# A change to a kernel

A Trainium2 kernel in raw Bass. Each change is traced through the code before it is run; then its result is given, and at the end why.

## The inputs

From the reference program:

~~~python
D_MODEL = 1024
BATCH = 1
SEQ = 2048
DEPTH = 1
DEC_BATCH = 1
DEC_SEQ = 64
PAST_LEN = 1024
CHUNK = 64
N_BRANCH = 4
W_BR = D_MODEL // 2
GMLP_CHUNK = 128
GMLP_HEADS = 4
GMLP_HD = W_BR // GMLP_HEADS
CONV_K = 31
POOL_WINDOWS = (2, 4, 8, 16)
POOL_GROUPS = len(POOL_WINDOWS)
POOL_GD = W_BR // POOL_GROUPS
POOL_STATE = max(POOL_WINDOWS) - 1
SHORT_K = 3
N_PARTS = 12
N_IN = N_PARTS * W_BR + N_BRANCH * D_MODEL
SPLITS = tuple(W_BR * i for i in range(1, N_PARTS + 1))
EPS = 1e-6
kernel_name = 'hybrid_gated_branch_streaming_step'
_drawn_inputs = setup_inputs
def setup_inputs(seed: int = 0) -> dict:
    key = jax.random.key(seed)
    ks = jax.random.split(key, 22)
    n = jax.random.normal
    f32 = jnp.float32
    return {
        'x_prompt': n(ks[0], (BATCH, SEQ, D_MODEL), f32),
        'x_sample': n(ks[1], (DEC_BATCH, DEC_SEQ, D_MODEL), f32),
        'state_conformer_conv': 0.5 * n(ks[2], (DEPTH, DEC_BATCH, CONV_K - 1, W_BR), f32),
        'state_pool': n(ks[3], (DEPTH, DEC_BATCH, POOL_STATE, W_BR), f32),
        'state_short_conv': 0.5 * n(ks[4], (DEPTH, DEC_BATCH, SHORT_K - 1, W_BR), f32),
        'g_pre': 1.0 + 0.05 * n(ks[5], (DEPTH, D_MODEL), f32),
        'g_post': 1.0 + 0.05 * n(ks[6], (DEPTH, D_MODEL), f32),
        'w_in': n(ks[7], (DEPTH, D_MODEL, N_IN), f32) * D_MODEL ** -0.5,
        'b_gate': 0.02 * n(ks[8], (DEPTH, N_BRANCH * D_MODEL), f32),
        'ln_v_g': 1.0 + 0.05 * n(ks[9], (DEPTH, W_BR), f32),
        'ln_v_b': 0.02 * n(ks[10], (DEPTH, W_BR), f32),
        'w_s': n(ks[11], (DEPTH, GMLP_HEADS, GMLP_CHUNK, GMLP_CHUNK), f32) * GMLP_CHUNK ** -0.5,
        'b_s': 1.0 + 0.1 * n(ks[12], (DEPTH, GMLP_HEADS, GMLP_CHUNK), f32),
        'conv_b_w': n(ks[13], (DEPTH, CONV_K, W_BR), f32) * CONV_K ** -0.5,
        'conv_b_bias': 0.02 * n(ks[14], (DEPTH, W_BR), f32),
        'ln_b_g': 1.0 + 0.05 * n(ks[15], (DEPTH, W_BR), f32),
        'ln_b_b': 0.02 * n(ks[16], (DEPTH, W_BR), f32),
        'pool_w': n(ks[17], (DEPTH, POOL_GROUPS, POOL_GD, POOL_GD), f32) * POOL_GD ** -0.5,
        'pool_scale': 1.0 + 0.1 * n(ks[18], (DEPTH, W_BR), f32),
        'conv_d_w': n(ks[19], (DEPTH, SHORT_K, W_BR), f32) * SHORT_K ** -0.5,
        'w_branch': n(ks[20], (DEPTH, N_BRANCH, W_BR, D_MODEL), f32) * W_BR ** -0.5,
        'w_out': n(ks[21], (DEPTH, D_MODEL, D_MODEL), f32) * D_MODEL ** -0.5,
    }
def setup_inputs(seed=0):
    import zlib
    import numpy as np
    out = dict(_drawn_inputs(seed))
    spreads = {}
    factors = {'state_short_conv': 8.768,
     'b_gate': 8.0,
     'ln_v_b': 2.725,
     'conv_b_bias': 6.788,
     'ln_b_g': 3.954,
     'ln_b_b': 23.286,
     'state_pool': 3.302,
     'pool_scale': 3.015,
     'b_s': 3.374}
    for name, (base, spread) in spreads.items():
        noise = np.random.default_rng([zlib.crc32(name.encode()), seed]).standard_normal(out[name].shape)
        drawn = base * np.exp(spread * noise) if base else spread * noise
        out[name] = __import__('jax').numpy.asarray(drawn.astype(out[name].dtype))
    for name, factor in factors.items():
        out[name] = (out[name] * factor).astype(out[name].dtype)
    return out
~~~

## The kernel

This version passes the check below. Parts that the changes do not touch are left out, as marked.

~~~python
import concourse.bass as bass
from concourse import mybir
F32 = mybir.dt.float32
F32R = mybir.dt.float32r
ALU = mybir.AluOpType
ACT = mybir.ActivationFunctionType
P = 128
DM = 1024
WB = 512
SEQ = 2048
DEC = 64
KT = DM // P
CT = WB // P
# ... lines 14 to 16 left out
SH = 2
EPS = 1e-6
BLK = 512
TPB = BLK // P
NBLK = SEQ // BLK
WMAX = BLK + DEC
RING = 4
# ... lines 24 to 35 left out
SEVEN = [("M", 4), ("G0", 4), ("D", 8), ("G1", 4), ("G2", 4), ("Z", 2), ("G3", 4)]
PAIRS = [(n, q) for n, c in SEVEN for q in range(c)]
# ... lines 38 to 48 left out
CHUNKS = 8
TOK = 2
N1 = WMAX - TOK * P
SEVEN0 = 2
NH = 2 * NPAIR
NH_ALL = NH + 2 * NB
HW = WB // 2
# ... lines 56 to 107 left out
def is_seven(j):
    return j >= SEVEN0
# ... lines 110 to 118 left out
def chunk_stream():
# ... lines 120 to 123 left out
    for j in range(SEVEN0, NBLK):
# ... lines 125 to 140 left out
        for p, (name, q) in enumerate(PAIRS):
            pair_at[j, p] = len(stream), counted
            g = PAIR_TILE[p]
            srcs = [("main", g, 0), ("sum", p, 1), ("sum", p, 2), ("sum", p, 0), ("main", g, 1), ("sum", p, 3),
# ... lines 145 to 147 left out
            for src in srcs:
                counted += 1
                put(src, ("chunk", counted))
# ... lines 151 to 157 left out
STREAM, STREAM_DONE, PAIR_AT, UNIT_AT = chunk_stream()
NS = len(STREAM)
TURN = (NS - 1) % CHUNKS // 2 + 1
def build(nc, x_t, x_rows, w_main, w_half, w_branch, cols, rows, bs_rows, ws_t, mask_t, pool_w, ident_in,
          st_conv, st_pool, st_short, y_t, y_rows, conv_p, pool_p, short_p, conv_s, pool_s,
          short_s, v_s):
    at = [0]
    def sb(name, shape, dt=F32, addr=None):
        n = 4
        for s in shape[1:]:
            n *= s
        if addr is None:
            addr = at[0]
            at[0] += (n + 31) // 32 * 32
        return nc.alloc_sbuf_tensor_at(name, list(shape), dt, offset=addr).ap()
    at[0] = (nc.sbuf_base + 31) // 32 * 32
    h_hi = sb("h_hi", [P, KT, WMAX], F32R)
    w_far = sb("w_far", [P, RING, 2, DM], F32R, addr=at[0] - KT * WMAX * 4)
# ... lines 176 to 181 stand in the diff
    out1_at = [out_at + CT * WMAX * 4, out_at + 3 * CT * WMAX * 4]
    raw_at = at[0]
    w_raw = [sb(f"w_raw{s}", [P, DM]) for s in range(RING)]
    g_tok = sb("g_tok", [P, DM], addr=raw_at)
    y_g = sb("y_g", [P, TOK, DM], addr=raw_at + DM * 4)
    pair_at = at[0]
    w_pair = [sb(f"w_pair{s}", [P, 2, DM], F32R) for s in range(RING)]
    w_near = sb("w_near", [P, RING, 2, DM], F32R, addr=pair_at)
    w_hi, w_lo = [w[:, 0, :] for w in w_pair], [w[:, 1, :] for w in w_pair]
    chunk = [sb(f"chunk{c}", [P, 2, WB], F32R, addr=pair_at + c * 2 * WB * 4) for c in range(CHUNKS)]
    s_parts = nc.dram_tensor("s_parts", (NPAIR + NB, 2, P, 4, 2, HW), F32).ap()
    split_main = nc.dram_tensor("split_main", (MAIN, P, 2, DM), F32).ap()
# ... lines 194 to 197 left out
    mg_lo, mg_hi = (sb(n, [P, CT, WMAX], F32R, addr=at[0] - o) for n, o in
# ... lines 199 to 201 left out
    a = at[0]
    merged = sb("merged", [P, KT, WMAX])
    yT = sb("yT", [P, KT, WMAX], addr=a)
    y_nat = sb("y_nat", [P, TPB, DM], addr=a)
    g_half = [sb("g_half0", [P, WB], addr=a + TPB * DM * 4)]
    v_n = sb("v_n", [P, BLK // P + 1, WB], addr=a)
# ... lines 208 to 239 left out
    h_row = sb("h_row", [P, WMAX], addr=a)
    sq_y = sb("sq_y", [P, WMAX], addr=a + EL * 4)
    sum_lo = sb("sum_lo", [P, WMAX], F32R, addr=a + EL * 4)
    g_half.append(sb("g_half1", [P, WB], addr=at[0]))
    tmp = sb("tmp", [P, WMAX])
    diag_at = at[0]
    diag_hi = sb("diag_hi", [P, BLK // P + 1, P], F32R)
    sum_hi = sb("sum_hi", [P, WMAX], F32R, addr=at[0] - (BLK // P + 1) * P * 4)
# ... lines 248 to 252 left out
    bs_at = at[0]
# ... lines 254 to 256 left out
    poolw = sb("poolw", [P, CT, P], addr=at[0])
# ... lines 258 to 261 left out
    smp_g, smp_c, smp_d = (sb(f"smp_{n}", [P, CT, w]) for n, w in (("g", CH), ("c", PH), ("d", SH)))
    stats = sb("stats", [P, 8, 6])
    mv = sb("mv", [P, 8, 2])
    msq = sb("msq", [P, 8])
    rstd = sb("rstd", [P, 8])
# ... lines 267 to 273 stand in the diff
        if j == NBLK - 1:
            t_at = [raw_at + n * part for n in range(3)] + [xr_at + n * part for n in (1, 2, 3)] + [diag_at, xr_at]
            t4_late = sb("t4_late", [P, CT, hw], F32R, addr=bs_at)
            assert part <= 2 * (BLK // P + 1) * P * 4
        else:
            t_at = [raw_at + n * part for n in range(4)] + [xr_at + n * part for n in range(4)]
# ... lines 280 to 285 stand in the diff
    side = nc.alloc_psum_tensor("side", [P, 2, 1024], F32).ap()
    sem = nc.alloc_semaphore
    w_landed = [sem(f"w_landed{s}") for s in range(RING)]
    w_hi_done, w_lo_done = sem("w_hi_done"), sem("w_lo_done")
    first_loaded = sem("first_loaded")
    ones_set, xg_hi_done, xg_ready = sem("ones_set"), sem("xg_hi_done"), sem("xg_ready")
    pre_ready, raw_sig_ready = sem("pre_ready"), sem("raw_sig_ready")
    split_stored = [sem(f"split_stored{s}") for s in range(RING)]
    const_loaded, const_ready, halo_zeroed = sem("const_loaded"), sem("const_ready"), sem("halo_zeroed")
    acc_done = sem("acc_done")
    acc_free = [sem(f"acc_free{s}") for s in range(2)]
    side_done, side_free = sem("side_done"), sem("side_free")
    z_sig_ready, sig_used = sem("z_sig_ready"), sem("sig_used")
    cpy_used, ext_used = sem("cpy_used"), sem("ext_used")
    vn_ready, pooled_ready, sums_ready = sem("vn_ready"), sem("pooled_ready"), sem("sums_ready")
    res_ready, merge_ready = sem("res_ready"), sem("merge_ready")
    xs_ready, h_hi_done, h_ready = sem("xs_ready"), sem("h_hi_done"), sem("h_ready")
    h_odd_ready = sem("h_odd_ready")
    sq_ready, sumsq_ready, diag_ready = sem("sq_ready"), sem("sumsq_ready"), sem("diag_ready")
    msq_ready, rstd_ready = sem("msq_ready"), sem("rstd_ready")
    ln_ready, lnsig_ready = sem("ln_ready"), sem("lnsig_ready")
    x_loaded = [sem(f"x_loaded{b}") for b in range(KT // 2)]
    o_done, o_taken = sem("o_done"), sem("o_taken")
    xn_loaded, dec_loaded = [sem(f"xn_loaded{h}") for h in range(2)], sem("dec_loaded")
    xres_loaded, y_ready, y_stored = sem("xres_loaded"), sem("y_ready"), sem("y_stored")
    lnv_loaded = sem("lnv_loaded")
    ln_used = sem("ln_used")
    far_landed = [sem(f"far_landed{s}") for s in range(RING)]
    tok_ready, tok_stored = sem("tok_ready"), sem("tok_stored")
    s_loaded = [sem(f"s_loaded{b}") for b in range(5)]
    s_summed, s_hi_done = sem("s_summed"), sem("s_hi_done")
# ... lines 317 to 323 stand in the diff
        return WMAX if j == NBLK - 1 else BLK
    def tiles(j):
        return [(0, WMAX // 2), (WMAX // 2, WMAX // 2)] if j == NBLK - 1 else [(0, BLK)]
    def n_tok(j):
        return BLK // P + (1 if j == NBLK - 1 else 0)
    def rows_of(t):
        return DEC if t == BLK // P else P
    def accv(s, j):
        if j == NBLK - 1:
            return acc[:, s, :, 0:WMAX // 2]
        return acc[:, s, 0, :]
# ... lines 335 to 341 left out
    def pieces(j, hist):
        out = []
        for t0, n, c0 in segments(j, hist):
            for b, (a0, m) in enumerate(tiles(j)):
                lo, hi = max(t0, a0), min(t0 + n, a0 + m)
                if lo < hi:
                    out.append((lo, hi - lo, c0 + lo - t0, b, lo - a0))
# ... lines 349 to 362 left out
    def half(j):
        return width(j) // 2
    def quarters(j):
        hw = half(j)
        return [zc[c][:, t * hw:(t + 1) * hw] for c in range(2) for t in range(2)]
    def banks(j, p):
        hw = half(j)
        if p >= 0 and PAIRS[p][0] == "D" and PAIRS[p][1] % 2:
            return [side[:, n // 2, n % 2 * 512:n % 2 * 512 + hw] for n in range(4)]
        return [acc[:, n // 2, n % 2, 0:hw] for n in range(4)]
# ... lines 373 to 375 left out
        return side[:, m % 2, :].rearrange("p (a n) -> p a n", a=2)[:, :, 0:WMAX // 2]
    def gp(j, p):
        return p if j == SEVEN0 else NPAIR + NB + p
    def chunk_no(j, p):
        return PAIR_AT[j, p][1]
# ... lines 381 to 386 stand in the diff
        if p < 0:
            return sum(sigs_of(*pair) for pair in PAIRS) + NB + p
        n = sum(sigs_of(*pair) for pair in PAIRS[:p])
        return n if j == SEVEN0 else n + NB + sum(sigs_of(*pair) for pair in PAIRS)
# ... lines 391 to 403 left out
    def rows_view(a, t0, n):
        return a[t0 * P:(t0 + n) * P, :].rearrange("(t p) c -> p t c", p=P)
    def out_bank(j, n):
        if n < CT:
            return acc[:, n // 2, n % 2, :]
        k = SIDE["P", j + 1] if j < NBLK - 1 else 0
        return side[:, (k + n // 2) % 2, n % 2 * 512:n % 2 * 512 + 512]
    def x_home(j):
        return xr if j == 0 else h_x
# ... lines 413 to 425 left out
    def _(sp):
# ... lines 427 to 430 left out
        def split_store(u, dst, n):
            sp.wait_ge(w_lo_done, u + 1)
            sp.dma_start(dst, f(w_pair[u % RING])[:, :, 0:n]).then_inc(split_stored[u % RING], 16)
        def s_load(h):
# ... lines 435 to 439 left out
            if h == NH:
                sp.wait_ge(xs_ready, KT * (SEVEN0 + 1))
# ... lines 442 to 467 left out
        for u, (name, r) in enumerate(units):
# ... lines 469 to 482 left out
            if u == RING - 1:
                for dst, src in [(bs_bc[:, :, :], bs_rows.partition_broadcast(P)),
                                 (ws[:, :, :], ws_t), (tmp[:, 0:P], mask_t), (poolw[:, :, :], pool_w),
                                 (smp_g[:, :, :], st_conv), (smp_c[:, :, :], st_pool), (smp_d[:, :, :], st_short)]:
                    sp.dma_start(dst, src).then_inc(const_loaded, 16)
# ... lines 488 to 497 left out
        def load_chunk(n):
            if n < CHUNKS:
                sp.wait_ge(acc_done, SEVEN0 * UPB + SEVEN_AT - RING + n // 2 + 1)
            else:
                of, count = STREAM_DONE[n - CHUNKS]
                sp.wait_ge(acc_done if of == "unit" else chunk_done, count)
            sp.dma_start(f(chunk[n % CHUNKS]), chunk_source(*STREAM[n])).then_inc(chunk_landed[n % CHUNKS], 16)
# ... lines 505 to 526 left out
        for m in (0, 1, 4, 2, 5, 3, 6, 7):
            if m < RING:
                slot = (m + TURN) % RING
                sp.wait_ge(chunk_done, last_chunk(slot))
                sp.dma_start(f(w_near)[:, slot, :, :], split_rows(MAIN0["O"] + m)).then_inc(w_landed[slot], 16)
            else:
                sp.wait_ge(chunk_done, chunk_no(NBLK - 1, NPAIR - 1) + 6)
                sp.dma_start(f(w_far)[:, m - RING, :, :], split_rows(MAIN0["O"] + m)).then_inc(far_landed[m - RING], 16)
# ... lines 535 to 540 left out
    def _(pool):
        def lo(u, n):
            pool.wait_ge(w_hi_done, u + 1)
            s = u % RING
            pool.tensor_tensor(w_lo[s][:, 0:n], w_raw[s][:, 0:n], f(w_hi[s])[:, 0:n],
                               ALU.subtract).then_inc(w_lo_done, 1)
        def tick(u):
            if u + AHEAD < UPB:
                lo(u + AHEAD, unit_tiles(u + AHEAD) * P)
# ... lines 550 to 588 left out
        def h_part(j, k):
            pool.wait_ge(h_hi_done, j * KT + k + 1)
            if is_seven(j):
                pool.wait_ge(t_summed, 4 * (j - SEVEN0) + (2 if k < CT else 4))
            w = width(j)
# ... lines 594 to 604 stand in the diff
                    power(TPB)
                if (name, r) in (("G2", 9), ("G3", 3)):
                    power(TPB + 1)
                if name == "O":
                    h_part(1, r)
                sum_steps(u)
        for j in range(1, NBLK):
            last = j == NBLK - 1
            if is_seven(j):
                if j == SEVEN0:
                    pool.wait_ge(acc_done, SEVEN0 * UPB)
# ... lines 616 to 618 left out
                if j == SEVEN0:
# ... lines 620 to 644 left out
    def _(act):
# ... lines 646 to 649 left out
        def tick(j, u, r, like):
            if j or isinstance(u, int) and u + AHEAD >= UPB:
                return
            s = (r + AHEAD) % RING
            n = unit_tiles(like + AHEAD) * P
            if not isinstance(u, int) or u >= 1:
                act.wait_ge(acc_done, u)
            stored = (u - r) * (16 // RING) + (r + AHEAD) // RING * 16
            if not isinstance(u, int) or stored:
                act.wait_ge(split_stored[s], stored)
            act.wait_ge(w_landed[s], (u - r) * (16 // RING) + ((r + AHEAD) // RING + 1) * 16)
            act.activation(w_hi[s][:, 0:n], w_raw[s][:, 0:n], ACT.Copy).then_inc(w_hi_done, 1)
# ... lines 662 to 669 left out
        def t_cast(j, t):
            act.wait_ge(t_summed, 4 * (j - SEVEN0) + (1, 3, 2, 4).index(t) + 1)
            act.activation(t_hi[j, t][:, :, :], t_sum[j, t][:, :, :], ACT.Copy).then_inc(t_hi_done, 1)
        def copy_p1(j, p):
            if p == 0:
                act.wait_ge(sig_used, 64 * j + 8)
            if -NB < p < 0 or p > 0 and PAIRS[p - 1][0] in "MDZ":
                act.wait_ge(pair_used, 2 * gp(j, p))
            elif p or j > SEVEN0:
                act.wait_ge(pair_sig, sigs_before(j, p))
            act.wait_ge(chunk_done, chunk_no(j, p) + 1)
            act.activation(quarters(j)[3], banks(j, p)[0], ACT.Copy).then_inc(p1_copied, 1)
        def ln_sigmoid(j, c):
            act.wait_ge(ln_ready, j * CT + c + 1)
            if c >= 2:
                act.wait_ge(ln_used, CT * (j - SEVEN0) + c - 1)
            act.activation(ext[c % 2][:, 0:width(j)], cb[:, c, 0:width(j)], ACT.Sigmoid,
                           bias=c1("ln_b", c), scale=c1("ln_g", c)).then_inc(lnsig_ready, 1)
        def seven_pairs(j):
            w = width(j)
            for p, (name, q) in enumerate(PAIRS):
# ... lines 691 to 696 left out
                if (name, q) == ("G0", 0) and j == NBLK - 1:
                    act.activation(t4_late[:, :, :], f(t_hi[j, 4])[:, :, :], ACT.Copy).then_inc(t_hi_done, 1)
                if name == "M" or name == "D" and q % 2:
                    act.wait_ge(pair_summed, 6 * gp(j, p) + 6)
                    act.activation(sig[0][:, 0:w], zc[1][:, 0:w], ACT.Sigmoid).then_inc(pair_sig, 1)
                elif name != "D":
                    for t in range(2):
                        bias = 0.0 if name == "Z" else c1("b_gate", BRANCHES[GATED[name][0]] * KT + gate_unit(p, t))
                        if p:
                            act.wait_ge(pair_used, 2 * gp(j, p) - 1 + t)
                        act.wait_ge(pair_summed, 6 * gp(j, p) + 5 + t)
# ... lines 708 to 722 left out
        def load_x_rows(j, h):
            act.dma_start(x_half[h][:, :, :], rows_view(x_rows, j * TPB + 2 * h, 2)).then_inc(xn_loaded[h], 16)
            if h and j == NBLK - 2:
                for n in range(4):
                    act.dma_start(x_dec[n][0:DEC, :], x_rows[SEQ:SEQ + DEC, n * HW:(n + 1) * HW]).then_inc(dec_loaded, 16)
# ... lines 728 to 737 left out
        def h_part(j, k):
            act.wait_ge(xs_ready, j * KT + k + 1)
            w = width(j)
            act.activation(h_hi[:, k, 0:w], x_home(j)[:, k, 0:w], ACT.Copy).then_inc(h_hi_done, 1)
        for dst, src in [(col[:, :], cols), (ident[:, :], ident_in)]:
            act.dma_start(dst, src).then_inc(first_loaded, 16)
# ... lines 744 to 760 left out
        for j in range(NBLK):
# ... lines 762 to 764 left out
            for c in range(NB if seven_b(j) else 0):
                p = c - NB
                copy_p1(j, p)
                act.wait_ge(pair_summed, 6 * gp(j, p) + 5)
                act.activation(sig[0][:, 0:width(j)], zc[0][:, 0:width(j)], ACT.Sigmoid).then_inc(pair_sig, 1)
            if seven_b(j):
                act.wait_ge(pair_used, 2 * gp(j, 0))
                for dst, src in [(lnv_g_bc, rows[0:WB]), (lnv_b_bc, rows[WB:2 * WB])]:
                    act.dma_start(dst, src.partition_broadcast(P)).then_inc(lnv_loaded, 16)
# ... lines 774 to 778 left out
            for r in range(0 if seven_b(j) else 8):
                u = u0 + r
                tick(j, u, r, u)
                if j == 0 and r < EARLY:
                    done(u)
                    act.activation(raw(u), acc[:, r % 2, 0, :], ACT.Copy).then_inc(acc_free[r % 2], 1)
# ... lines 785 to 798 left out
            for r in range(4):
# ... lines 800 to 802 left out
                if last and r == 3:
                    act.activation(v_smp[0:DEC, :], acc[0:DEC, 1, 0, :], ACT.Copy).then_inc(acc_free[1], 1)
# ... lines 805 to 905 left out
            if last:
# ... lines 907 to 910 left out
                act.dma_start(g_tok[:, :], rows[2 * WB:2 * WB + DM].partition_broadcast(P)).then_inc(xres_loaded, 16)
                act.wait_ge(states_ready, 1)
                for dst, src in [(conv_p, halo_g), (pool_p, halo_c), (short_p, halo_d),
                                 (conv_s, smp_g), (pool_s, smp_c), (short_s, smp_d)]:
                    act.dma_start(dst, src[:, :, :]).then_inc(states_stored, 16)
# ... lines 916 to 951 left out
    def _(dve):
        msqs = [0]
        def rstd_sum(j, k, half=False):
# ... lines 955 to 964 left out
        def rstd_diag(j, half=False, split=True):
# ... lines 966 to 978 left out
        def rstd_rows(j, k, half=False, split=True):
# ... lines 980 to 1004 left out
        def t_low(j, t, casts):
            dve.wait_ge(t_hi_done, 4 * (j - SEVEN0) + casts)
            dve.tensor_tensor(t_lo[j, t][:, :, :], t_sum[j, t][:, :, :], f(t_hi[j, t])[:, :, :],
                               ALU.subtract).then_inc(t_lo_done, 1)
        def t_sums(j):
            hw = half(j)
# ... lines 1011 to 1022 left out
        def y_part(n):
# ... lines 1024 to 1028 left out
            dve.tensor_tensor(x, x, y, ALU.add).then_inc(y_ready, 1)
        def ready_at(s, half):
            dve.wait_ge(acc_free[s], half + 1)
        def result(j, buf, c, semaphore=None, before=None):
            w = width(j)
            hi = out_hi[buf][:, bass.ds(c, 1), 0:w].rearrange("p o w -> p (o w)")
            lo = out_lo[buf][:, bass.ds(c, 1), 0:w].rearrange("p o w -> p (o w)")
# ... lines 1036 to 1040 left out
            dve.tensor_tensor(lo, tmp[:, 0:w], f(hi), ALU.subtract).then_inc(res_ready, 1)
        def conv_step(j, t):
            dve.drain()
            for c in range(CT):
                for t0, n, c0 in segments(j, CH):
                    src = glu[:, c, bass.ds(c0 - CH + t, n)]
                    dst = cb[:, c, t0:t0 + n]
# ... lines 1048 to 1056 left out
        def w_low(u):
# ... lines 1058 to 1066 left out
        for k in range(1, KT):
            dve.wait_ge(sq_ready, k + 1)
            dve.drain()
            dve.tensor_tensor(sq_x[:, 0:BLK], merged[:, 0, 0:BLK] if k == 1 else sq_x[:, 0:BLK],
                              merged[:, k, 0:BLK], ALU.add)
# ... lines 1072 to 1082 left out
        def h_odd(k):
            dve.wait_ge(h_hi_done, k + 1)
            dve.tensor_tensor(h_lo[:, k, 0:BLK], xr[:, k, 0:BLK], f(h_hi)[:, k, 0:BLK],
# ... lines 1086 to 1091 left out
        for j in range(NBLK):
            last = j == NBLK - 1
            ub = j * UPB
            w = width(j)
            dve.wait_ge(acc_done, ub + (0 if seven_b(j) else 2))
            dve.drain()
# ... lines 1098 to 1125 stand in the diff
                        dve.drain().then_inc(acc_free[s], NB)
                if p == NPAIR - 1:
# ... lines 1128 to 1133 stand in the diff
                dve.wait_ge(pair_sig, sigs_before(j, p) + 1)
                dve.drain()
                for t0, n, c0 in segments(j, CH):
                    dve.tensor_tensor(glu[:, c, c0:c0 + n], zc[1][:, t0:t0 + n], sig[0][:, t0:t0 + n], ALU.mult)
                dve.drain().then_inc(pair_used, 2)
# ... lines 1139 to 1196 left out
            dve.tensor_scalar(msq[:, 0:TPB], mv[:, 0:TPB, 1], EPS, None, ALU.add).then_inc(msq_ready, 1)
# ... lines 1198 to 1206 left out
            if last:
# ... lines 1208 to 1212 left out
                dve.tensor_scalar(msq[0:DEC, 0:1], mv[0:DEC, TPB, 1:2], EPS, None, ALU.add).then_inc(msq_ready, 1)
# ... lines 1214 to 1222 left out
            def pool_chunk(c):
# ... lines 1224 to 1227 left out
                for s in range(c + 1):
                    d = 1 << s
                    lo = 2 * d - 1
                    dst = bufs[s % 2]
# ... lines 1232 to 1352 left out
            def merge(ph, start, end, conv_at=None, after=(), before=()):
# ... lines 1354 to 1356 left out
                def body(i):
                    for r in range(2):
                        m = i * 2 + r
                        half = i * 2 + (u0 // 2 + r)
                        ready_at(0, half)
                        dve.wait_ge(acc_done, i * 4 + (u0 + 2 * r + 2))
                        dst = merged[:, bass.ds(m, 1), 0:w].rearrange("p o w -> p (o w)")
# ... lines 1364 to 1393 left out
            def seven_merge(p, t):
                name, q = PAIRS[p]
                m = gate_unit(p, t)
                dve.wait_ge(chunk_done, chunk_no(j, p) + 8 + t)
# ... lines 1398 to 1501 left out
            def split_merged(m):
                b, c = m // CT, m % CT
                src, hi, lo = merged[:, m, 0:w], merged_hi[b][:, c, 0:w], merged_lo[b][:, c, 0:w]
                dve.tensor_copy(hi, src)
                dve.drain()
                dve.tensor_tensor(lo, src, f(hi), ALU.subtract).then_inc(merge_ready, 1)
            if not is_seven(j):
                merge(0, 0, 4, conv_at=6)
            def body_d(i, par):
# ... lines 1511 to 1515 left out
                half = u // 2 + 2 * i
# ... lines 1517 to 1523 left out
                for tap in range(3):
                    for t0, m, c0 in segments(j, SH):
                        src, dst = e[:, c0 - SH + tap:c0 - SH + tap + m], tmp[:, t0:t0 + m]
# ... lines 1527 to 1558 left out
            def seven_d(i):
# ... lines 1560 to 1569 left out
                for tap in range(3):
                    for t0, m, c0 in segments(j, SH):
                        src, dst = e[:, c0 - SH + tap:c0 - SH + tap + m], tmp[:, t0:t0 + m]
# ... lines 1573 to 1665 left out
        def y_pair(m, job):
# ... lines 1667 to 1669 left out
            dve.tensor_tensor(x_end[:, m:m + 2, :], x_end[:, m:m + 2, :], yT[:, m:m + 2, 0:N1],
                              ALU.add).then_inc(y_ready, 1)
        def tok_half(t, hf):
            dve.wait_ge(acc_done, NU + 2 * t + hf + 1)
            dve.bn_stats(stats[:, 2 * t + hf, :], acc[:, t, hf, :])
            if hf:
# ... lines 1676 to 1680 left out
                dve.tensor_scalar(msq[:, 0:1], msq[:, 0:1], EPS, None, ALU.add).then_inc(msq_ready, 1)
# ... lines 1682 to 1684 left out
        def tok_end(t):
            dve.wait_ge(rstd_ready, msqs[0])
            dve.drain()
            for hf in range(2):
                s = slice(hf * WB, (hf + 1) * WB)
                dve.scalar_tensor_tensor(y_g[:, t, s], y_g[:, t, s], rstd[:, 0:1], x_tok[:, t, s],
                                         ALU.mult, ALU.add).then_inc(tok_ready, 1)
        j = NBLK - 1
        k = SIDE["Y", NBLK]
        rstd_rows(j, k, half=True)
# ... lines 1695 to 1709 left out
    def _(pe):
        def landed(n):
            pe.wait_ge(chunk_landed[n % CHUNKS], 16 * (n // CHUNKS) + 16)
# ... lines 1713 to 1717 left out
        def run_unit(j, u, half, r, rhs_hi, rhs_lo, nk, per_k=None):
            s, slot = r % 2, r % RING
            if not isinstance(half, int) or half >= 1:
                pe.wait_ge(acc_free[s], half)
# ... lines 1722 to 1807 left out
        def early_unit(u):
# ... lines 1809 to 1812 left out
            for k in range(KT):
# ... lines 1814 to 1819 left out
                for n, (wt, mv_) in enumerate([(w_hi, xg_hi), (w_hi, xg_lo), (w_lo, xg_hi)]):
                    ins = pe.matmul(acc[:, s, 0, 0:BLK], wt[slot][:, k * P:(k + 1) * P], mv_(k),
                                    start=(k == 0 and n == 0), stop=(k == KT - 1 and n == 2))
            ins.then_inc(acc_done, 1)
        for j in range(NBLK):
            last = j == NBLK - 1
            w = width(j)
# ... lines 1827 to 1834 stand in the diff
                summed = STREAM[n][0] == "sum"
                for k in range(CT):
                    for c, (w_part, r_part) in enumerate(((0, 0), (0, 1), (1, 0))):
                        at_half = w_part * HW + k % 2 * P
                        w_k = wt[:, k // 2, at_half:at_half + P] if summed else wt[:, w_part, k * P:(k + 1) * P]
                        ins = pe.matmul(bank, w_k, rhs[r_part][:, k, :],
                                        start=(k == 0 and c == 0), stop=(k == CT - 1 and c == 2))
                ins.then_inc(chunk_done, 1)
            def b_pairs():
                for c in range(NB):
                    p = c - NB
                    n, g, bank = PAIR_AT[j, p][0], gp(j, p), banks(j, p)
# ... lines 1847 to 1849 left out
                    else:
                        pe.wait_ge(pair_summed, 6 * g - 2)
                    product(n, h11, bank[0])
                    if c == 0:
                        pe.wait_ge(t_lo_done, 4 * (j - SEVEN0) + 4)
                    else:
                        pe.wait_ge(pair_summed, 6 * g - 1)
                    product(n + 1, tt[2], bank[1])
                    if c == 0:
                        pe.wait_ge(acc_free[1], ub // 2)
                    else:
                        pe.wait_ge(pair_summed, 6 * g)
# ... lines 1862 to 1865 left out
                    pe.wait_ge(p1_copied, g + 1)
                    product(n + 4, h21, bank[0])
                    pe.wait_ge(pair_summed, 6 * g + 1)
                    product(n + 5, h22, bank[1])
                    pe.wait_ge(pair_summed, 6 * g + 2)
# ... lines 1871 to 1948 left out
            def gated(ph, start, end, job=None):
                b = OUTBUF[ph]
                def body(i, u, half):
                    for r in (0, 2):
# ... lines 1953 to 1955 left out
                        run_unit(j, u + r + 1, half + r // 2, r + 1, out_hi[b], out_lo[b], CT)
# ... lines 1957 to 1962 left out
            def branch_unit(n, b, m):
                landed(n)
                wt = chunk[n % CHUNKS]
                for k in range(CT):
                    for c, (w_part, rhs) in enumerate(((0, out_hi[b]), (0, out_lo[b]), (1, out_hi[b]))):
                        for t, (t0, m_) in enumerate(tiles(j)):
                            ins = pe.matmul(side[:, m % 2, t * 512:t * 512 + m_], wt[:, w_part, k * P:(k + 1) * P],
                                            rhs[:, k, t0:t0 + m_],
                                            start=(k == 0 and c == 0), stop=(k == CT - 1 and c == 2))
                ins.then_inc(chunk_done, 1)
            def l_job(k, n):
                slot_free(k)
                pe.wait_ge(sums_ready, n)
                for t0, m in side_pieces(j):
                    for c, part in enumerate((sum_hi, sum_lo)):
                        ins = pe.matmul(side[:, k % 2, t0:t0 + m], ones[:, :], part[:, t0:t0 + m],
                                        start=(c == 0), stop=(c == 1))
                ins.then_inc(side_done, 1)
            def seven_pairs():
                u0, kl, kh = ub + SEVEN_AT, SIDE["L", j], SIDE.get(("H", j + 1))
# ... lines 1983 to 1988 stand in the diff
                    elif same:
                        pe.wait_ge(pair_summed, 6 * g - 2)
# ... lines 1991 to 2007 stand in the diff
                            l_job(kl, 2 * j + 1)
                        elif q == 2:
                            pe.wait_ge(sums_ready, 2 * j + 2)
                            sum_job(j, kl + 1, sq_y, mean_wb[:, 0:1])
                        else:
                            row_job(j, kl + 2)
                    if name == "G3" and q == 2 and not last:
                        pe.wait_ge(pair_used, 2 * g)
# ... lines 2016 to 2031 stand in the diff
                            pe.wait_ge(res_ready, 16 * j + 4 * ph + 4)
                        for t in range(2):
                            pe.wait_ge(pair_used, 2 * g - 1 + t)
                            if (name, q) == ("G0", 0):
# ... lines 2036 to 2038 left out
                            if name == "G3" and q == 2 and not last and t == kh % 2:
                                pe.wait_ge(side_free, kh + 1)
                            branch_unit(n + 7 + t, OUTBUF[ph], gate_unit(p, t))
            def body4(i, u, half):
                for r in range(4):
                    run_unit(j, u + r, half + r // 2, r, h_hi, h_lo, KT)
            if is_seven(j):
# ... lines 2046 to 2068 left out
            def out_weights(u, k):
# ... lines 2070 to 2076 left out
                if k < RING:
                    slot = (k + TURN) % RING
                    pe.wait_ge(w_landed[slot], (SEVEN0 * UPB + SEVEN_AT) * (16 // RING) + 16)
# ... lines 2080 to 2082 left out
            def bank_free(u, n):
                if n % 2 == 0 and n < CT:
                    pe.wait_ge(acc_free[n // 2], u // 2)
                elif n % 2 == 0:
                    if not last:
                        pe.wait_ge(side_free, SIDE["P", j + 1])
                    if is_seven(j):
                        slot = n // 2 % 2 if last else (SIDE["P", j + 1] + n // 2) % 2
                        pe.wait_ge(pair_used, 2 * gp(j, NPAIR) - 1 + slot)
            def out_step(u, k, banks, wt):
                for n in banks:
                    if k == 0:
                        bank_free(u, n)
                    bank = out_bank(j, n)
# ... lines 2097 to 2108 left out
            def out_unit(u, k):
                wt = out_weights(u, k)
                pe.wait_ge(merge_ready, j * KT + k + 1)
                out_step(u, k, range(KT), wt)
            def out_first(u):
                wt = out_weights(u, 0)
# ... lines 2115 to 2117 left out
            def tok_tile(t, jobs=()):
                jobs = dict(jobs)
                pe.wait_ge(acc_free[t], NU // 2)
                for hf in range(2):
                    for k in range(KT):
                        wt = w_near[:, (k + TURN) % RING, :, :] if k < RING else w_far[:, k % RING, :, :]
# ... lines 2124 to 2203 left out
    ins, args = {}, []
# ... lines 2205 to 2219 left out
~~~

## The check

Each version is built for the chip and then run in the instruction-level simulator with its race detector on. The run must end, and the outputs must be finite and agree with the reference within bounds. A version can fail by a data race, a semaphore race, a deadlock, NaN or inf, wrong values, a read of memory that it has not written, or a refusal by the build. The simulator fills memory that was never written with NaN and refuses most reads of bytes that still belong to an earlier tile.

## Change 1, to the kernel above

~~~diff
--- before.py
+++ after.py
@@ -176,6 +176,7 @@
     diag = sb("diag", [P, BLK // P + 1, P], addr=at[0] - KT * WMAX * 4 + RING * 2 * DM * 4)
     h_x = sb("h_x", [P, KT, WMAX], addr=at[0])
     h_lo = sb("h_lo", [P, KT, WMAX], F32R)
+    h_both = sb("h_both", [P, 2, KT, WMAX], F32R, addr=at[0] - 2 * KT * WMAX * 4)
     out_at = at[0]
     out_hi = [sb(f"out_hi{b}", [P, CT, WMAX], F32R) for b in range(2)]
     out_lo = [sb(f"out_lo{b}", [P, CT, WMAX], F32R) for b in range(2)]
@@ -267,7 +268,7 @@
     rstd_hi = sb("rstd_hi", [P, 8], F32R)
     rstd_lo = sb("rstd_lo", [P, 8])
     nhalf = sb("nhalf", [P, 8])
-    t_hi, t_lo, t_sum = {}, {}, {}
+    t_hi, t_lo, t_sum, t_both = {}, {}, {}, {}
     for j in range(SEVEN0, NBLK):
         hw = (WMAX if j == NBLK - 1 else BLK) // 2
         part = CT * hw * 4
@@ -280,6 +281,7 @@
         for n, t in enumerate((1, 2, 3, 4)):
             t_hi[j, t] = sb(f"t_hi{j}_{t}", [P, CT, hw], F32R, addr=t_at[2 * n])
             t_lo[j, t] = sb(f"t_lo{j}_{t}", [P, CT, hw], F32R, addr=t_at[2 * n + 1])
+            t_both[j, t] = sb(f"t_both{j}_{t}", [P, 2, CT, hw], F32R, addr=t_at[2 * n]) if j < NBLK - 1 else None
             t_sum[j, t] = sb(f"t_sum{j}_{t}", [P, CT, hw], addr=t_at[2 * n + 1])
     assert at[0] <= nc.sbuf_usable_end, (at[0], nc.sbuf_usable_end)
     acc = nc.alloc_psum_tensor("acc", [P, 2, 2, 512], F32).ap()
@@ -317,7 +319,7 @@
     s_lo_done, s_stored = sem("s_lo_done"), [sem(f"s_stored{b}") for b in range(4)]
     t_summed, t_hi_done, t_lo_done = sem("t_summed"), sem("t_hi_done"), sem("t_lo_done")
     chunk_landed = [sem(f"chunk_landed{c}") for c in range(CHUNKS)]
-    chunk_done, p1_copied = sem("chunk_done"), sem("p1_copied")
+    chunk_done, p1_copied, p1_low_added = sem("chunk_done"), sem("p1_copied"), sem("p1_low_added")
     pair_summed, pair_sig, pair_used = sem("pair_summed"), sem("pair_sig"), sem("pair_used")
     states_ready, states_stored, v_stored = sem("states_ready"), sem("states_stored"), sem("v_stored")
     def width(j):
@@ -381,6 +383,11 @@
     def gate_unit(p, t):
         name, q = PAIRS[p]
         return 2 * q + t
+    def is_wide(j, p):
+        return j == SEVEN0 and p >= 0 and PAIRS[p][0] == "G3"
+    def wide_low(j, p, b):
+        hw = half(j)
+        return acc[:, b // 2, b % 2, hw:2 * hw]
     def sigs_of(name, q):
         return q % 2 if name == "D" else 1 if name == "M" else 2
     def sigs_before(j, p):
@@ -594,11 +601,13 @@
             pool.tensor_tensor(h_lo[:, k, 0:w], x_home(j)[:, k, 0:w], f(h_hi)[:, k, 0:w], ALU.subtract).then_inc(h_ready, 1)
         pool.wait_ge(w_lo_done, 2)
         lo(2, DM)
+        lo(3, DM)
         power(TPB + 1)
         for name, count in SECTIONS:
             for r in range(count):
                 u = UNIT0[name] + r
-                tick(u)
+                if u:
+                    tick(u)
                 if name == "B" and 2 <= r < 6:
                     h_part(0, 2 * (r - 2))
                 if (name, r) == ("C", 1):
@@ -1098,28 +1107,7 @@
             dve.tensor_copy(glu[:, :, 0:CH], halo_g[:, :, :])
             if last:
                 dve.tensor_copy(glu[:, :, CH + BLK:2 * CH + BLK], smp_g[:, :, :])
-            def pair_sums(p, between=None):
-                n, g = chunk_no(j, p), gp(j, p)
-                bank = banks(j, p)
-                c11, c12, c21, c22 = quarters(j)
-                dve.wait_ge(p1_copied, g + 1)
-                dve.wait_ge(chunk_done, n + 2)
-                dve.tensor_tensor(c12, bank[1], c22, ALU.add).then_inc(pair_summed, 1)
-                dve.wait_ge(chunk_done, n + 3)
-                dve.drain()
-                dve.tensor_tensor(c21, bank[2], c12, ALU.add).then_inc(pair_summed, 1)
-                if between:
-                    between()
-                dve.wait_ge(chunk_done, n + 5)
-                dve.tensor_tensor(c11, bank[0], c22, ALU.add)
-                dve.drain()
-                dve.tensor_tensor(c12, bank[3], c12, ALU.add)
-                dve.tensor_tensor(c22, bank[3], c21, ALU.add).then_inc(pair_summed, 2)
-                dve.wait_ge(chunk_done, n + 6)
-                dve.drain()
-                dve.tensor_tensor(c12, bank[1], c12, ALU.add).then_inc(pair_summed, 1)
-                dve.wait_ge(chunk_done, n + 7)
-                dve.tensor_tensor(c21, bank[2], c21, ALU.add).then_inc(pair_summed, 1)
+            def pairs_end(p):
                 if p == -1:
                     dve.drain().then_inc(acc_done, 2 * NB)
                     for s in range(2):
@@ -1128,6 +1116,67 @@
                     dve.drain().then_inc(acc_done, SEVEN_UNITS)
                     for s in range(2):
                         dve.drain().then_inc(acc_free[s], SEVEN_UNITS // 2)
+            def add_low(dst, p, b):
+                dve.drain()
+                return dve.tensor_tensor(dst, wide_low(j, p, b), dst, ALU.add)
+            def wide_pair_sums(p, between=None):
+                n, g = chunk_no(j, p), gp(j, p)
+                bank = banks(j, p)
+                c11, c12, c21, c22 = quarters(j)
+                dve.wait_ge(p1_copied, g + 1)
+                add_low(c22, p, 0).then_inc(p1_low_added, 1)
+                dve.wait_ge(chunk_done, n + 2)
+                dve.drain()
+                dve.tensor_tensor(c12, bank[1], c22, ALU.add)
+                add_low(c12, p, 1).then_inc(pair_summed, 1)
+                dve.wait_ge(chunk_done, n + 3)
+                dve.drain()
+                dve.tensor_tensor(c21, bank[2], c12, ALU.add)
+                add_low(c21, p, 2).then_inc(pair_summed, 1)
+                if between:
+                    between()
+                dve.wait_ge(chunk_done, n + 5)
+                dve.tensor_tensor(c11, bank[0], c22, ALU.add)
+                dve.drain()
+                dve.tensor_tensor(c12, bank[3], c12, ALU.add)
+                dve.tensor_tensor(c22, bank[3], c21, ALU.add)
+                add_low(c11, p, 0)
+                dve.tensor_tensor(c12, wide_low(j, p, 3), c12, ALU.add)
+                dve.tensor_tensor(c22, wide_low(j, p, 3), c22, ALU.add).then_inc(pair_summed, 2)
+                dve.wait_ge(chunk_done, n + 6)
+                dve.drain()
+                dve.tensor_tensor(c12, bank[1], c12, ALU.add)
+                add_low(c12, p, 1).then_inc(pair_summed, 1)
+                dve.wait_ge(chunk_done, n + 7)
+                dve.tensor_tensor(c21, bank[2], c21, ALU.add)
+                add_low(c21, p, 2).then_inc(pair_summed, 1)
+                pairs_end(p)
+            def pair_sums(p, between=None):
+                if is_wide(j, p):
+                    wide_pair_sums(p, between)
+                    return
+                n, g = chunk_no(j, p), gp(j, p)
+                bank = banks(j, p)
+                c11, c12, c21, c22 = quarters(j)
+                dve.wait_ge(p1_copied, g + 1)
+                dve.wait_ge(chunk_done, n + 2)
+                dve.tensor_tensor(c12, bank[1], c22, ALU.add).then_inc(pair_summed, 1)
+                dve.wait_ge(chunk_done, n + 3)
+                dve.drain()
+                dve.tensor_tensor(c21, bank[2], c12, ALU.add).then_inc(pair_summed, 1)
+                if between:
+                    between()
+                dve.wait_ge(chunk_done, n + 5)
+                dve.tensor_tensor(c11, bank[0], c22, ALU.add)
+                dve.drain()
+                dve.tensor_tensor(c12, bank[3], c12, ALU.add)
+                dve.tensor_tensor(c22, bank[3], c21, ALU.add).then_inc(pair_summed, 2)
+                dve.wait_ge(chunk_done, n + 6)
+                dve.drain()
+                dve.tensor_tensor(c12, bank[1], c12, ALU.add).then_inc(pair_summed, 1)
+                dve.wait_ge(chunk_done, n + 7)
+                dve.tensor_tensor(c21, bank[2], c21, ALU.add).then_inc(pair_summed, 1)
+                pairs_end(p)
             for c in range(NB if seven_b(j) else 0):
                 p = c - NB
                 pair_sums(p)
@@ -1827,8 +1876,21 @@
             ub = j * UPB
             hw = half(j)
             h11, h21, h22 = ([h[:, c0:c0 + CT, t0:t0 + hw] for h in (h_hi, h_lo)]
+                             + [h_both[:, :, c0:c0 + CT, t0:t0 + hw]]
                              for c0, t0 in ((0, 0), (CT, 0), (CT, hw)))
-            tt = {n: [t_hi[j, n], t_lo[j, n]] for n in range(1, 5)} if is_seven(j) else {}
+            tt = {n: [t_hi[j, n], t_lo[j, n], t_both[j, n]] for n in range(1, 5)} if is_seven(j) else {}
+            def wide_product(n, rhs, b):
+                landed(n)
+                wt = chunk[n % CHUNKS]
+                summed = STREAM[n][0] == "sum"
+                both = acc[:, b // 2, b % 2, 0:2 * hw].rearrange("p (a n) -> p a n", a=2)
+                for k in range(CT):
+                    at_half = k % 2 * P
+                    w_top = wt[:, k // 2, at_half:at_half + P] if summed else wt[:, 0, k * P:(k + 1) * P]
+                    w_low = wt[:, k // 2, HW + at_half:HW + at_half + P] if summed else wt[:, 1, k * P:(k + 1) * P]
+                    pe.matmul(both, w_top, rhs[2][:, :, k, :], start=(k == 0), stop=False)
+                    ins = pe.matmul(both[:, 0, :], w_low, rhs[0][:, k, :], start=False, stop=(k == CT - 1))
+                ins.then_inc(chunk_done, 1)
             def product(n, rhs, bank):
                 landed(n)
                 wt = chunk[n % CHUNKS]
@@ -1983,6 +2045,11 @@
                 for p, (name, q) in enumerate(PAIRS):
                     n, g = PAIR_AT[j, p][0], gp(j, p)
                     bank = banks(j, p)
+                    def one(n, rhs, b):
+                        if is_wide(j, p):
+                            wide_product(n, rhs, b)
+                        else:
+                            product(n, rhs, bank[b])
                     same = (name, q) != ("G1", 0) and (name != "D" or q == 0)
                     if p == 0:
                         pe.wait_ge(acc_free[0], u0 // 2)
@@ -1991,17 +2058,17 @@
                     else:
                         pe.wait_ge(pair_summed, 6 * g - 6)
                         pe.wait_ge(pair_used, 2 * gp(j, PAIRS.index(("D", 0))))
-                    product(n, h11, bank[0])
+                    one(n, h11, 0)
                     if p == 0:
                         pe.wait_ge(t_lo_done, 4 * (j - SEVEN0) + 4)
                     elif same:
                         pe.wait_ge(pair_summed, 6 * g - 1)
-                    product(n + 1, tt[2], bank[1])
+                    one(n + 1, tt[2], 1)
                     if p == 0:
                         pe.wait_ge(acc_free[1], u0 // 2)
                     elif same:
                         pe.wait_ge(pair_summed, 6 * g)
-                    product(n + 2, tt[3], bank[2])
+                    one(n + 2, tt[3], 2)
                     if name == "G2" and q:
                         pe.wait_ge(pair_used, 2 * g)
                         if q == 1:
@@ -2016,16 +2083,18 @@
                         row_job(j + 1, kh)
                     if name == "M":
                         m_job(q)
-                    product(n + 3, tt[1], bank[3])
+                    one(n + 3, tt[1], 3)
                     pe.wait_ge(p1_copied, g + 1)
-                    product(n + 4, h21, bank[0])
+                    if is_wide(j, p):
+                        pe.wait_ge(p1_low_added, q + 1)
+                    one(n + 4, h21, 0)
                     pe.wait_ge(pair_summed, 6 * g + 1)
-                    product(n + 5, h22, bank[1])
+                    one(n + 5, h22, 1)
                     pe.wait_ge(pair_summed, 6 * g + 2)
                     if last and (name, q) == ("D", 0):
                         pe.wait_ge(t_hi_done, 4 * (j - SEVEN0) + 5)
                         tt[4][0] = t4_late
-                    product(n + 6, tt[4], bank[2])
+                    one(n + 6, tt[4], 2)
                     if name[0] == "G":
                         ph = GATED[name][0]
                         if q == 0:
~~~

### Trace

1. Hunks in order.
- H1: `h_both` [P, 2, KT, WMAX] F32R, an alias at `at[0] - 2*KT*WMAX*4`, over `h_hi` and `h_lo`.
- H2: new dict `t_both`.
- H3: `t_both[j,t]` [P, 2, CT, hw] F32R at `t_at[2n]` for j < 3, otherwise None.
- H4: semaphore `p1_low_added`.
- H5: `is_wide` (j == 2, pairs "G3", p = 26..29); `wide_low` = `acc[:, b//2, b%2, hw:2*hw]`.
- H6: Pool issues `lo(3, DM)` before `power(TPB + 1)` and skips `tick(0)`.
- H7/H8: the tail of `pair_sums` becomes `pairs_end`; new `add_low` and `wide_pair_sums`.
- H9: third list entry in `h11/h21/h22` and `tt`; new `wide_product`.
- H10 to H12: `one()` dispatches; PE waits `p1_low_added >= q + 1`.

2. H1. KT*WMAX*4 = 8*576*4 = 18432 B, a multiple of 32. `h_hi` advances `at` by 18432. `w_far`, `diag` and `h_x` pass `addr=` and do not advance it. `h_lo` advances it by 18432. So `h_both[:,0]` = `h_hi` and `h_both[:,1]` = `h_lo`. No space is added.

3. H3. For j = 2: hw = 256, part = 4*256*4 = 4096. `t_at` = raw_at+0, 4096, 8192, 12288, then the same offsets from xr_at. Each `t_hi` at `t_at[2n]` is followed directly by `t_lo` at `t_at[2n+1]`, 4096 higher, so `t_both` covers hi then lo. For j = 3 the entry is None, and `rhs[2]` is read only when `is_wide`, which needs j == 2. The `h_both` slices are formed for every j, largest t0+hw = 288+288 = 576, in range.

4. Who writes the alias bytes? For the operands of block 2's products, ACT writes `h_hi` and `t_hi` under F32R names; Pool writes `h_lo` and DVE `t_lo` under F32R names. Nothing writes under `h_both` or `t_both`. These are fixed-address raw tensors that add no tile. The bytes are the ones `product` read at the same point of the PE stream. `t_lo_done >= 4` is waited at p == 0, 26 pairs earlier. The written dtype matches the read dtype. Whether the simulator tracks ownership per alias name is not printed; the bytes themselves are written and ordered.

5. H6. Was `tick(0)` equal to `lo(3, DM)`? `tick(0)` is `lo(AHEAD, unit_tiles(AHEAD)*P)`. AHEAD and `unit_tiles` are left out. The prologue ends at `lo(2, DM)` and `w_lo_done` counts consecutively, so the next u is 3, and ACT's `act.wait_ge(acc_done, u)` for slot (r+AHEAD)%4 fits AHEAD = 3 with RING = 4. Unit 3 lies in the first section like unit 2, which uses DM. The count of `w_lo_done` increments is unchanged.

6. Does the move deadlock? `lo(3)` now waits `w_hi_done >= 4` ahead of `power(TPB+1)`. That count comes from ACT's `tick(0, 0, ...)` in `for r in range(0 if seven_b(j) else 8)`. With u = 0 it skips `acc_done`; stored = 0 + 3//4*16 = 0, so no `split_stored` wait; it waits `w_landed[3] >= 16`, a DMA. A cycle needs an ACT instruction before this tick to depend on `power`. Most of ACT lines 744 to 778 and the body of `power` are left out. The printed lines show no such dependency. `lo(2)` and `lo(3)` touch slots 2 and 3, disjoint.

7. `wide_product` shapes. `both` = a whole bank, 512 fp32, as [P, 2, 256]; moving operand `rhs[2][:, :, k, :]` is [P, 2, 256], 512 columns. The Trainium skill, "PSUM — Partial Sum Buffer", allows one bank of 512 fp32 per matmul. Dim 0 is still the partition. The `a` step is 8*576 = 4608 elements for `h_both` and 1024 for `t_both`, both below the 16-bit limit.

8. Accumulation bits. At k = 0 the first matmul has `start=True`, clears the bank and writes all 512 columns, setting their bits. `w_low × hi` adds into columns 0..255. k = 1..3 add on. Result: low columns = top·hi + low·hi, upper columns = top·lo; together the three terms of `product`. The weight slices match `at_half = w_part*HW + k%2*P`. One `chunk_done` increment on the last matmul, as before; matmuls complete in program order per the same page. For G3, `banks` returns `acc[:, n//2, n%2, 0:hw]`, consistent with index b.

9. Values in `wide_pair_sums`. ACT copies the low half of P1 into c22; `add_low(c22, p, 0)` completes it. c12 = P2 + c22, both halves. c21 = P3 + c12. c11 = bank0 (P5) + c22, then upper half. c12 and c22 each get both halves of bank3. Then P6 into c12, P7 into c21. Every half is added once. `pair_summed` increments: 1+1+2+1+1 = 6, unchanged.

10. DVE same-engine order. Each `add_low` starts with `dve.drain()`. `add_low(c22)` → drain → c12. After `add_low(c21, p, 2)` comes `c11 = bank0 + c22`; c22 was written several drains earlier. c22 is overwritten after the drain that follows the c11 read. `add_low(c11)` drains, then c11, c12, c22 are three disjoint in-place writes. A drain precedes `c12 += bank1`. `c21 += bank2` follows the c12 add, disjoint, and the c21 reader (`c22 = bank3 + c21`) is two drains back. Each instruction has one PSUM input.

11. Bank 0. ACT reads it after `chunk_done >= n+1`; DVE reads the upper half after `p1_copied >= g+1`, so after ACT and after PE. PE rewrites it at n+4 after `p1_copied` and `p1_low_added >= q+1`. The semaphore gets one increment per wide pair: q = 0 → 1, q = 3 → 4, and only j = 2 uses it. No cycle: `add_low(c22)` needs only P1.

12. Bank 0, next pair. G3 has `same` True, so PE waits `pair_summed >= 6g-2`, the fourth count of the previous pair. That `+2` sits on the last c22 add, behind `add_low(c11, p, 0)` on DVE's in-order queue but with no drain between them. The passing code had a drain between the bank 0 read and that increment. The skill's "PSUM — Partial Sum Buffer" page states that the queue is strict FIFO and that engine-attached increments fire on completion; the c11 add is two instructions earlier in one pipeline. The old `+2` likewise covered the undrained `c12 = bank3 + c12` read and write before it. Residual risk is small.

13. Banks 1 to 3. Bank 1: n+5 waits 6g+1, which now rides on `add_low(c12, p, 1)`, the last reader; next pair waits 6g-1. Bank 2: 6g+2 and 6g, each on `add_low(c21, p, 2)`. Bank 3: rewritten at n+3 after the waits on 6g, which exceed count four.

14. Upper halves of `acc` for other users. During the seven pairs, `branch_unit` and `l_job` use `side`. `row_job` and `m_job` are left out; `m_job` runs only for "M". After p = 29, `pairs_end` drains and increments `acc_done` and `acc_free`; `bank_free` waits `acc_free` before the out units write full banks with their own start. For p == -1 the non-wide path still calls `pairs_end`.

15. Weighing. No printed line shows a fault. The riskiest new access is DVE's read of bank 0's upper half against PE's rewrite at n+4, closed by `pe.wait_ge(p1_low_added, q + 1)`. Open points lie in unseen lines: the Pool reorder and handling of the alias operands. The version is expected to pass.

Verdict before the run: it passes the check (chance of passing: 77 in 100).

### Result

The version read memory that it had not written, or went out of bounds.

~~~text
RuntimeError: Attempt to read data for sbuf tensor h_both_54 (id: 11) accessed memory that's potentially conflicting with
  - h_hi_49 (line 172, 
~~~

## Trying a fix

The message, cut after "(line 172, ", refuses a read through `h_both_54` (id 11) because its bytes may conflict with `h_hi_49`. By the printed numbering, line 172 is the shared `return nc.alloc_sbuf_tensor_at(...)`; the number names no use. ACT's `h_part` writes `h_hi` and Pool's writes `h_lo`. The first wide product at ("G3", 0), block 2, then reads `h11[2]`, a slice of the separate allocation `h_both`, under which nothing was written. The addresses agree; the owner of the bytes does not. The added `h_both` allocation set this off. `t_both` has the same slip: writes go to `t_hi` and `t_lo`. Writer and wide reader must share one allocation. Making the halves views of it cures every writer at once and keeps the two-part matmul. Block 3 keeps its separate tensors, since its parts are not all adjacent.

~~~diff
--- before.py
+++ after.py
@@ -172,10 +172,11 @@
         return nc.alloc_sbuf_tensor_at(name, list(shape), dt, offset=addr).ap()
     at[0] = (nc.sbuf_base + 31) // 32 * 32
-    h_hi = sb("h_hi", [P, KT, WMAX], F32R)
+    h_both = sb("h_both", [P, 2, KT, WMAX], F32R, addr=at[0])
+    h_hi, h_lo = h_both[:, 0, :, :], h_both[:, 1, :, :]
+    at[0] += KT * WMAX * 4
     w_far = sb("w_far", [P, RING, 2, DM], F32R, addr=at[0] - KT * WMAX * 4)
     diag = sb("diag", [P, BLK // P + 1, P], addr=at[0] - KT * WMAX * 4 + RING * 2 * DM * 4)
     h_x = sb("h_x", [P, KT, WMAX], addr=at[0])
-    h_lo = sb("h_lo", [P, KT, WMAX], F32R)
-    h_both = sb("h_both", [P, 2, KT, WMAX], F32R, addr=at[0] - 2 * KT * WMAX * 4)
+    at[0] += KT * WMAX * 4
     out_at = at[0]
     out_hi = [sb(f"out_hi{b}", [P, CT, WMAX], F32R) for b in range(2)]
@@ -280,7 +281,11 @@
             t_at = [raw_at + n * part for n in range(4)] + [xr_at + n * part for n in range(4)]
         for n, t in enumerate((1, 2, 3, 4)):
-            t_hi[j, t] = sb(f"t_hi{j}_{t}", [P, CT, hw], F32R, addr=t_at[2 * n])
-            t_lo[j, t] = sb(f"t_lo{j}_{t}", [P, CT, hw], F32R, addr=t_at[2 * n + 1])
-            t_both[j, t] = sb(f"t_both{j}_{t}", [P, 2, CT, hw], F32R, addr=t_at[2 * n]) if j < NBLK - 1 else None
+            if j < NBLK - 1:
+                t_both[j, t] = sb(f"t_both{j}_{t}", [P, 2, CT, hw], F32R, addr=t_at[2 * n])
+                t_hi[j, t], t_lo[j, t] = t_both[j, t][:, 0, :, :], t_both[j, t][:, 1, :, :]
+            else:
+                t_both[j, t] = None
+                t_hi[j, t] = sb(f"t_hi{j}_{t}", [P, CT, hw], F32R, addr=t_at[2 * n])
+                t_lo[j, t] = sb(f"t_lo{j}_{t}", [P, CT, hw], F32R, addr=t_at[2 * n + 1])
             t_sum[j, t] = sb(f"t_sum{j}_{t}", [P, CT, hw], addr=t_at[2 * n + 1])
     assert at[0] <= nc.sbuf_usable_end, (at[0], nc.sbuf_usable_end)
~~~

Every write of a high or low half now goes through the allocation that the wide matmul reads. The two additions of 18432 bytes keep `w_far`, `diag`, `h_x` and `out_at` where they were, and no count changes. `w_hi` already shows that a sliced view passes through `f`. The risks are left-out uses of the halves and faults hidden by this early stop, chiefly the undrained bank 0 read before `pair_summed`. A pass is more likely than not. Chance of passing: 77 in 100.

The patched version passed the check.

The run confirms that the allocation the wide matmul reads must also be the one its writers use. It does not test the `t_both` hunk alone, and the version was not run on a chip. The views move no byte, wait or count, so the patch quiets the check while the program does the same as before. It gives up no overlap and keeps the two-part matmul.

## Why change 1 failed

The rule comes from the failing run and the stated check: bytes belong to the tensor that last wrote them, and most reads through another tensor are refused, this matmul's among them. Before the change, `product` read `rhs[r_part]`, the same tensors that the writers filled.

The wide matmul reads bytes that `product` read at that point, so only the checker objects.

The trace in hindsight. Step 4 held the deciding fact and let it go. It states "Nothing writes under `h_both` or `t_both`", then says "These are fixed-address raw tensors that add no tile", which is false for the checker: each allocation has its own id in the message. The step left ownership per alias name open as not printed and fell back on written and ordered bytes. The check refuses most reads of bytes that still belong to an earlier tile, and `sb` calls `nc.alloc_sbuf_tensor_at(name, ...)` for every name. Comparing with `w_near` or `chunk`, each loaded under its own name, would have shown the difference.

Step 15 wrongly placed "handling of the alias operands" in unseen lines. Its opening, "No printed line shows a fault", is also false: the `sb("h_both", ...)` line and its reader `rhs[2][:, :, k, :]` both stand in the diff. Step 10 miscounts: three drains, not two, lie between `c22 = bank[3] + c21` and the next write of `c21`. The undrained bank 0 read that step 12 weighs is untouched in the patched version, which passed.

To carry over. When a change allocates a new named SBUF tensor over existing ones to read them as one operand, list the writers under the new name. If there are none, expect the simulator to refuse the first read, even when addresses and waits are right.
